# A change to a kernel

A Trainium2 kernel in Tile for eight cores. Each change is traced through the code before it is run; then its result is given, and at the end why.

## The inputs

From the reference program:

~~~python
D_MODEL = 1024
BATCH = 1
SEQ = 512
DEPTH = 2
CHUNK = 64
N_MEM = 256
SB_HEADS = 8
SB_HEAD_DIM = 64
SB_WIDTH = SB_HEADS * SB_HEAD_DIM
SB_BLOCK = 128
CV_WIDTH = D_MODEL // 2
CV_KERNEL = 31
SC_WIDTH = D_MODEL // 2
SC_KERNEL = 3
N_BRANCH = 3
OFF_SB = 0
OFF_CV = OFF_SB + 3 * SB_WIDTH
OFF_SC = OFF_CV + 2 * CV_WIDTH
OFF_GATE = OFF_SC + 3 * SC_WIDTH
IN_WIDTH = OFF_GATE + N_BRANCH * D_MODEL
XA_HEADS = 4
XA_HEAD_DIM = D_MODEL // XA_HEADS
PEER_HEADS = 8
N_KEYS = 128
N_EXPERTS = N_KEYS * N_KEYS
PEER_KEY_DIM = 128
PEER_TOPK = 16
PEER_BLOCK = 128
kernel_name = "hybrid_sb_conformer_shortconv_peer_block"
_drawn_inputs = setup_float32
def setup_float32(seed: int = 0) -> dict:
    key = jax.random.key(0)
    ks = jax.random.split(key, 24)
    f32 = jnp.float32
    nrm = lambda k, shape, s: jax.random.normal(k, shape, f32) * s
    gain = lambda k, shape: 1.0 + 0.01 * jax.random.normal(k, shape, f32)
    L, D = DEPTH, D_MODEL
    return {
        "x": jax.random.normal(ks[0], (BATCH, SEQ, D), f32),
        "mem": jax.random.normal(ks[1], (BATCH, N_MEM, D), f32),
        "norm_mix_g": gain(ks[2], (L, D)),
        "w_in": nrm(ks[3], (L, D, IN_WIDTH), D ** -0.5),
        "conv_dw_w": nrm(ks[4], (L, CV_KERNEL, CV_WIDTH), CV_KERNEL ** -0.5),
        "conv_dw_b": nrm(ks[5], (L, CV_WIDTH), 0.01),
        "conv_ln_g": gain(ks[6], (L, CV_WIDTH)),
        "conv_ln_b": nrm(ks[7], (L, CV_WIDTH), 0.01),
        "sc_w": nrm(ks[8], (L, SC_KERNEL, SC_WIDTH), SC_KERNEL ** -0.5),
        "w_branch": nrm(ks[9], (L, N_BRANCH, SB_WIDTH, D), SB_WIDTH ** -0.5),
        "b_gate": nrm(ks[10], (L, N_BRANCH * D), 0.01),
        "w_out": nrm(ks[11], (L, D, D), D ** -0.5),
        "norm_xa_g": gain(ks[12], (L, D)),
        "norm_mem_g": gain(ks[13], (L, D)),
        "xa_wq": nrm(ks[14], (L, D, D), D ** -0.5),
        "xa_wkv": nrm(ks[15], (L, D, 2 * D), D ** -0.5),
        "xa_wo": nrm(ks[16], (L, D, D), D ** -0.5),
        "norm_ffn_g": gain(ks[17], (L, D)),
        "peer_wq": nrm(ks[18], (L, D, PEER_HEADS * 2 * PEER_KEY_DIM), D ** -0.5),
        "peer_keys": nrm(ks[19], (L, PEER_HEADS, 2, N_KEYS, PEER_KEY_DIM), PEER_KEY_DIM ** -0.5),
        "peer_u": nrm(ks[20], (L, N_EXPERTS, D), D ** -0.5),
        "peer_v": nrm(ks[21], (L, N_EXPERTS, D), PEER_HEADS ** -0.5),
        "final_g": gain(ks[22], (D,)),
    }
def setup_float32(seed=0):
    import zlib
    import numpy as np
    out = dict(_drawn_inputs(seed))
    spreads = {}
    factors = {'conv_ln_g': 3.082,
     'conv_ln_b': 3.306,
     'b_gate': 3.616,
     'norm_xa_g': 5.547,
     'norm_mem_g': 4.755,
     'final_g': 31.926,
     'norm_ffn_g': 3.615}
    for name, (base, spread) in spreads.items():
        noise = np.random.default_rng([zlib.crc32(name.encode()), seed]).standard_normal(out[name].shape)
        drawn = base * np.exp(spread * noise) if base else spread * noise
        out[name] = __import__('jax').numpy.asarray(drawn.astype(out[name].dtype))
    for name, factor in factors.items():
        out[name] = (out[name] * factor).astype(out[name].dtype)
    return out
def setup_inputs():
    return {k: jnp.asarray(v).astype(jnp.bfloat16) for k, v in setup_float32(0).items()}
~~~

## The kernel

This version passes the check below. Parts that the changes do not touch are left out, as marked.

~~~python
# ... lines 1 to 4 stand in the diff
    tile_mesh_allgather_device,
    tile_mesh_alltoall_device,
    tile_mesh_reducescatter_device,
)
F32 = mybir.dt.float32
BF = mybir.dt.bfloat16
I32 = mybir.dt.int32
FH = mybir.dt.float16
# ... lines 13 to 15 left out
RG = [list(range(8))]
# ... lines 17 to 29 left out
def kernel(tc, ins, outs):
    nc = tc.nc
    V, S, G, PE, SY = nc.vector, nc.scalar, nc.gpsimd, nc.tensor, nc.sync
    es = contextlib.ExitStack()
    with es:
        sb = es.enter_context(tc.tile_pool(name="sb", bufs=1))
# ... lines 36 to 50 stand in the diff
            [
                np.eye(128, dtype=np.float32),
                -(i128[:, None] >= i128[None, :]).astype(np.float32),
                -np.ones((128, 128), np.float32),
                lt,
                (1.0 - lt) * np.float32(-1e30),
                np.full((128, 128), 1.0 / 1024, np.float32),
                np.full((128, 128), 1.0 / 512, np.float32),
# ... lines 59 to 87 stand in the diff
        for nm, rows in (("norm_mix_g", 16), ("norm_xa_g", 16), ("norm_mem_g", 16), ("norm_ffn_g", 16),
                         ("conv_ln_g", 8), ("conv_ln_b", 8), ("b_gate", 6), ("final_g", 8)):
            src = ins[nm]
            if nm == "final_g":
# ... lines 92 to 116 stand in the diff
            w = T([128, 8, 1024], BF, tag)
# ... lines 118 to 128 stand in the diff
            W["wm", l] = load_wm(l)
            W["wg", l] = load_wg(l)
        def load_mix(l):
# ... lines 132 to 153 stand in the diff
        a0 = prow_at["conv_ln_g"]
        V.tensor_scalar(hcol[:, :], pcol[:, a0:a0 + 22], 0.5, None, ALU.mult)
        def gcol(nm, l):
            o = prow_at[nm] + 8 * l
            return pcol[:, o:o + 8]
        I2 = T([128, 64], F32, "I2")
        V.tensor_tensor(I2[:, :], ident[:, 0:64], ident[:, 64:128], ALU.add)
        def build_diag(l):
            w2 = T([128, 18], F32, "w2")
            V.memset(w2[:, :], 0.0)
            S.mul(w2[0:64, 0:16], ccol[0:64, l * 31:l * 31 + 16], 0.5)
            S.mul(w2[64:128, 0:15], ccol[64:128, l * 31 + 16:l * 31 + 31], 0.5)
            o = 62 + 3 * l
            S.copy(w2[0:64, 16:17], ccol[0:64, o:o + 1])
            S.copy(w2[64:128, 16:17], ccol[64:128, o + 1:o + 2])
            S.copy(w2[0:64, 17:18], ccol[0:64, o + 2:o + 3])
            dg = T([128, 18, 64], FH, "dg")
            V.tensor_tensor(dg[:, :, :], bc(I2[:, :].unsqueeze(1), (128, 18, 64)),
# ... lines 172 to 178 stand in the diff
        def rms(gc, out, lo=None):
            sq = T([128, 8, 64], BF, "b1", 3)
            S.activation(sq[:, :, :], hT[:, :, :], AF.Square)
            hg = T([128, 8, 64], F32, "f2", 3)
            V.tensor_tensor(hg[:, :, :], hT[:, :, :], bc(gc.unsqueeze(2), (128, 8, 64)), ALU.mult)
            ms = PS([128, 64])
# ... lines 185 to 254 stand in the diff
            qT = MZ[0:64, 2560:3072]
# ... lines 256 to 301 stand in the diff
            S.activation(th[:, :], p_c[64:128, :], AF.Tanh, scale=0.5)
            ub = YG[:, 3072:3614]
            V.memset(ub[0:64, 0:30], 0.0)
            V.memset(ub[64:128, 0:14], 0.0)
# ... lines 306 to 315 stand in the diff
            S.copy(xs[64:128, :], p_x[:, :])
            p_b = PS()
            proj(p_b[:, :], wm, 320, 448)
            S.copy(xs[0:64, :], p_b[0:64, :])
            sbuf_ = T([128, 514], FH, "scb")
            V.memset(sbuf_[0:64, 0:2], 0.0)
            V.memset(sbuf_[64:128, 0:1], 0.0)
# ... lines 323 to 351 stand in the diff
                PE.matmul(p_m[:, :], lhsT=onesC, rhs=uc[:, a, :], start=a == 0, stop=a == 3)
            mean = T([128, 64], F32, "mse", 2)
            S.copy(mean[:, :], p_m[:, :])
            xc = T([128, 4, 64], F32, "f2", 3)
            V.tensor_tensor(xc[:, :, :], uc, bc(mean[:, :].unsqueeze(1), (128, 4, 64)), ALU.subtract)
            xq = T([128, 4, 64], BF, "b1", 3)
            V.tensor_tensor(xq[:, :, :], xc[:, :, :], xc[:, :, :], ALU.mult)
            p_q = PS([128, 64])
# ... lines 360 to 367 stand in the diff
            tt = T([128, 4, 64], F32, "f2", 3)
# ... lines 369 to 377 stand in the diff
                        PE.matmul(p_p[:, d, :], lhsT=wsl, rhs=Yc[:, a, n, :], start=a == 0, stop=a == 3)
# ... lines 379 to 401 stand in the diff
            w = W["wq", l]
            p_q = PS([128, 8, 64])
            for d in range(8):
                for k in range(16):
                    PE.matmul(p_q[:, d, :], lhsT=w[:, k // 2, d * 128:(d + 1) * 128], rhs=(hn, hl)[k % 2][:, k // 2, :],
                              start=k == 0, stop=k == 15)
            q = T([128, 8, 64], FH, "b1", 3)
            S.mul(q[:, :, :], p_q[:, :, :], 1.0 / 16)
# ... lines 410 to 420 left out
            V.reduce_max(nmx[:, :], p_s[:, :, :], axis=AX.X)
            V.tensor_scalar(nmx[:, :], nmx[:, :], -1.0, None, ALU.mult)
            ssum = T([128, 2], F32, "ssum")
            ex = T([128, 2, 256], F32, "f2", 3)
            for hh in range(2):
                S.activation(ex[:, hh, :], p_s[:, hh, :], AF.Exp, bias=nmx[:, hh:hh + 1], accum_out=ssum[:, hh:hh + 1])
            V.reciprocal(ssum[:, :], ssum[:, :])
# ... lines 428 to 434 stand in the diff
            aT = T([128, 4, 128], FH, "b1", 3)
            V.tensor_copy(aT[:, :, :], p_t[:, :, :])
            p_o = PS([128, 8, 64])
            for hd in range(4):
                hp, hh = hd // 2, hd % 2
                for cb in range(2):
                    for mb in range(2):
                        PE.matmul(p_o[:, 2 * hd + cb, :],
# ... lines 443 to 445 left out
            S.copy(o[:, :, :], p_o[:, :, :])
            dense(W["wo", l], o, 1.0)
            dump(f"hxa{l}", hT[:, :, :])
        def load_u(l):
            W["u", l] = [load_rows(ins["peer_u"], l, g, f"UV{g}") for g in range(4)]
        def load_v(l):
            W["v", l] = [load_rows(ins["peer_v"], l, g, f"UV{g}") for g in range(4)]
# ... lines 453 to 473 stand in the diff
                if e % 2:
                    V.tensor_copy(dst, p_t[:, :, :])
                else:
                    S.copy(dst, p_t[:, :, :])
            W["UT", l] = UT
# ... lines 479 to 485 stand in the diff
            W["kT", l] = kT
        SEGS = ((0, 1, 16, 0), (1, 2, 8, 16), (3, 2, 4, 32), (5, 11, 2, 40))
        NC_ = 62
        def peer(l):
            hn = T([128, 8, 64], FH, "b1", 3)
            rms(gcol("norm_ffn_g", l), hn[:, :, :])
            HF = T([128, 8, 8, 64], FH, "HF")
# ... lines 493 to 498 left out
            for b in range(2):
                p_q = PS([128, 8, 64])
# ... lines 501 to 506 left out
            ks = []
            for hf in range(2):
# ... lines 509 to 561 left out
                V.tensor_tensor(g3[:, 0, :].rearrange("p (a n) -> p a n", a=2), ge[:, :, :],
                                bc(gs[:, :].unsqueeze(2), (128, 2, 16)), ALU.mult)
                gT = T([128, 3, 32], F32, "gT")
                V.transpose(out=gT[:, :, :].rearrange("p a n -> p (a n)"), in_=g3[:, :, :].rearrange("p a n -> p (a n)"))
                gb = T([128, 3, 32], FH, "gb", 2)
                V.tensor_copy(gb[:, :, :], gT[:, :, :])
                dump(f"gb{l}{hf}", gb[:, :, :])
                ks.append(gb)
# ... lines 570 to 616 stand in the diff
                            zv = Z[e // 8][:, e % 8, :].rearrange("p (s t) -> p s t", t=64)[:, :, 32 * hf:32 * hf + 32]
                            PE.matmul(p_y[:, j, :], lhsT=Vt[e // 4][:, e % 4, d * 128:(d + 1) * 128], rhs=zv,
                                      start=e == 0, stop=e == 15)
                    dst = YS[:, hf, :].rearrange("p (s d t) -> p s d t", s=8, t=32)[:, :, 2 * db:2 * db + 2, :]
                    src = p_y[:, :, :].rearrange("p d (s t) -> p s d t", t=32)
                    if db % 2:
                        V.tensor_copy(dst, src)
                    else:
                        S.copy(dst, src)
                tile_mesh_reducescatter_device(tc, yr[:, hf, :], YS[:, hf, :].rearrange("p (s f) -> p s f", s=8),
                                               "R p S f -> S p f", replica_groups=RG)
# ... lines 628 to 650 stand in the diff
        V.tensor_copy(fs[:, :], p_f[:, :, :].rearrange("p a b -> p (a b)"))
        FA = T([128, 8, 512], BF, "HF")
        tile_mesh_allgather_device(tc, FA[:, :, :], fs[:, :], "R p f -> S p R f", replica_groups=RG)
        for hh in range(2):
            SY.dma_start(out=outs[0][0, :, hh * 512:(hh + 1) * 512].rearrange("(s t) d -> t s d", t=64),
                         in_=FA[64 * hh:64 * hh + 64, :, :])
~~~

## The check

Each version is built for the chip and then run in the instruction-level simulator with its race detector on. The run must end, and the outputs must be finite and agree with the reference within bounds. A version can fail by a data race, a semaphore race, a deadlock, NaN or inf, wrong values, a read of memory that it has not written, or a refusal by the build. The simulator fills memory that was never written with NaN and refuses most reads of bytes that still belong to an earlier tile. Tile gives a tile its slot at its first write; tiles of one tag take their slots in the order in which the code first writes them, while other ready work may be reordered; a deadlock over slots is found when the kernel is built.

## Change 1, to the kernel above

~~~diff
--- before.py
+++ after.py
@@ -1,4 +1,5 @@
 import contextlib
+import ml_dtypes
 import numpy as np
 from concourse import bass, mybir
 from concourse.kernels.custom_comms.mesh import (
@@ -36,15 +37,28 @@
         pp = es.enter_context(tc.tile_pool(name="pp", bufs=1, space=bass.MemoryType.PSUM))
         def T(shape, dt, tag, bufs=None):
             return sb.tile(shape, dt, name=tag, tag=tag, bufs=bufs)
-        def PS(shape=(128, 512), dt=F32, tag="ps", bufs=6):
-            return pp.tile(list(shape), dt, name=tag, tag=tag, bufs=bufs)
+        NB = {"ps": 2, "z": 4, "tp": 2}
+        def PS(shape=(128, 512), dt=F32, tag="ps", bufs=None):
+            return pp.tile(list(shape), dt, name=tag, tag=tag, bufs=NB[tag])
+        DEP = mybir.DependencyInfo(mybir.DependencyClass.Sync, mybir.DependencyReason.DATA)
+        flight = []
+        gates = []
+        def ld(out, in_, depth=3):
+            i = SY.dma_start(out=out, in_=in_).ins
+            if len(flight) >= depth:
+                tc.add_manual_dep(i, flight[-depth].name, DEP, reason="pace")
+            for g in gates:
+                tc.add_manual_dep(i, g.name, DEP, reason="gate")
+            gates.clear()
+            flight.append(i)
+        def gate(i):
+            gates.append(i.ins)
         def dump(name, ap):
             if DUMP is not None:
                 d = nc.dram_tensor("dbg_" + name, list(ap.shape), ap.dtype, kind="ExternalOutput")
                 nc.sync.dma_start(out=d[tuple(slice(None) for _ in ap.shape)], in_=ap)
         def bc(ap, shape):
             return ap.to_broadcast(list(shape))
-        pid = SY.partition_id()
         i128 = np.arange(128)
         lt = (i128[:, None] < i128[None, :]).astype(np.float32)
         cst = np.concatenate(
@@ -59,29 +73,41 @@
             ],
             axis=1,
         ).astype(np.float32)
-        cst_d = nc.inline_tensor(cst, name="cst")
+        cst_d = nc.inline_tensor(cst.astype(ml_dtypes.bfloat16), name="cst")
+        xin = T([64, 1024], BF, "f2", 3)
+        SY.dma_start(out=xin[:, :], in_=ins["x"][0, :, :])
         cons = T([128, 7, 128], BF, "cons")
-        G.dma_start(out=cons[:, :, :], in_=cst_d[:, :].rearrange("p (a b) -> p a b", b=128))
+        S.dma_start(out=cons[:, :, :], in_=cst_d[:, :].rearrange("p (a b) -> p a b", b=128))
         ident, ntri, nones, mask01, mbias, onesD, onesC = (cons[:, i, :] for i in range(7))
-        identf = T([128, 128], F32, "Yc")
+        identf = T([128, 128], F32, "ccode")
         V.tensor_copy(identf[:, :], ident)
         identh = T([128, 128], FH, "identh")
         V.tensor_copy(identh[:, :], ident)
-        sel_np = np.zeros((8, 128, 2), np.float32)
-        sel_np[:4, :, 0] = 1.0
-        sel_np[4:, :, 1] = 1.0
-        sel_d = nc.inline_tensor(sel_np, name="sel")
-        sel = T([128, 2], F32, "sel")
-        SY.dma_start(out=sel[:, :], in_=sel_d[bass.ds(pid, 1), :, :].rearrange("o p c -> (o p) c"))
         iota_i = T([128, 128], I32, "iota_i")
         G.iota(iota_i[:, :], [[1, 128]], base=0, channel_multiplier=0)
         iotaE = T([128, 128, 16], BF, "iotaE")
         G.iota(iotaE[:, :, :], [[1, 128], [0, 16]], base=0, channel_multiplier=0,
                allow_small_or_imprecise_dtypes=True)
-        mhalf = T([128, 64], F32, "mhalf")
-        V.memset(mhalf[:, :], -0.5)
-        xin = T([64, 1024], BF, "f2", 3)
-        SY.dma_start(out=xin[:, :], in_=ins["x"][0, :, :])
+        MAGIC = float(0x5F1FFFF9)
+        RC = 0.703952253
+        def rsq(out, src, scale, eps):
+            shp = list(out.shape)
+            m = T(shp, F32, "rsm")
+            y = T(shp, F32, "rsy")
+            t = T(shp, F32, "rst")
+            m, y, t = (v[tuple(slice(None) for _ in shp)] for v in (m, y, t))
+            if scale is None:
+                V.tensor_scalar(m, src, eps, None, ALU.add)
+            else:
+                V.tensor_scalar(m, src, scale, eps, ALU.mult, ALU.add)
+            V.tensor_scalar(t.bitcast(I32), m.bitcast(I32), 1, None, ALU.logical_shift_right)
+            V.tensor_scalar(y.bitcast(I32), t.bitcast(I32), -1.0, MAGIC, ALU.mult, ALU.add)
+            V.tensor_tensor(t, y, y, ALU.mult)
+            V.scalar_tensor_tensor(t, t, -1.0, m, ALU.mult, ALU.mult)
+            V.scalar_tensor_tensor(y, t, 2.38924456, y, ALU.add, ALU.mult)
+            V.tensor_tensor(t, y, y, ALU.mult)
+            V.scalar_tensor_tensor(t, t, -0.5 * RC ** 3, m, ALU.mult, ALU.mult)
+            V.scalar_tensor_tensor(out, t, 1.5 * RC, y, ALU.add, ALU.mult)
         prow = T([94, 128], BF, "cand")
         r = 0
         prow_at = {}
@@ -92,25 +118,32 @@
                 v = src[:].rearrange("(k p) -> k p", p=128)
             else:
                 v = src[:, :].rearrange("l (k p) -> (l k) p", p=128)
-            SY.dma_start(out=prow[r:r + rows, :], in_=v)
+            (SY if nm == "norm_mix_g" else S).dma_start(out=prow[r:r + rows, :], in_=v)
             prow_at[nm] = r
             r += rows
         crow = T([70, 128], BF, "cand2")
         for hf in range(2):
             cs = slice(hf * 64, hf * 64 + 64)
-            SY.dma_start(out=crow[0:62, cs], in_=ins["conv_dw_w"][:, :, :].rearrange("l k c -> (l k) c"))
-            SY.dma_start(out=crow[62:68, cs], in_=ins["sc_w"][:, :, :].rearrange("l k c -> (l k) c"))
-            SY.dma_start(out=crow[68:70, cs], in_=ins["conv_dw_b"][:, :])
+            S.dma_start(out=crow[0:62, cs], in_=ins["conv_dw_w"][:, :, :].rearrange("l k c -> (l k) c"))
+            S.dma_start(out=crow[62:68, cs], in_=ins["sc_w"][:, :, :].rearrange("l k c -> (l k) c"))
+            S.dma_start(out=crow[68:70, cs], in_=ins["conv_dw_b"][:, :])
+        pid = SY.partition_id()
+        sel_np = np.zeros((8, 128, 2), np.float32)
+        sel_np[:4, :, 0] = 1.0
+        sel_np[4:, :, 1] = 1.0
+        sel_d = nc.inline_tensor(sel_np, name="sel")
+        sel = T([128, 2], F32, "sel")
+        SY.dma_start(out=sel[:, :], in_=sel_d[bass.ds(pid, 1), :, :].rearrange("o p c -> (o p) c"))
         def load_wm(l):
             wm = T([128, 8, 512], BF, "wm")
             wsrc = ins["w_in"][l, :, 0:4096].rearrange("(k p) (g c) -> k p g c", p=128, c=512)
             for k in range(8):
-                SY.dma_start(out=wm[:, k, :].rearrange("p (g c) -> p g c", c=64),
-                             in_=wsrc[k][:, :, bass.ds(pid * 64, 64)])
+                ld(out=wm[:, k, :].rearrange("p (g c) -> p g c", c=64),
+                             in_=wsrc[k][:, :, bass.ds(pid * 64, 64)], depth=8)
             return wm
         def load_wg(l):
             wg = T([128, 8, 384], BF, "wg")
-            SY.dma_start(out=wg[:, :, :],
+            ld(out=wg[:, :, :],
                          in_=ins["w_in"][l, :, 4096:7168].rearrange("(k p) c -> p k c", p=128)[:, :, bass.ds(pid * 384, 384)])
             return wg
         def load_sq(src, tag, parts=2):
@@ -118,11 +151,11 @@
             v = src.rearrange("(k p) c -> p k c", p=128)
             st = 8 // parts
             for i in range(parts):
-                SY.dma_start(out=w[:, i * st:(i + 1) * st, :], in_=v[:, i * st:(i + 1) * st, :])
+                ld(out=w[:, i * st:(i + 1) * st, :], in_=v[:, i * st:(i + 1) * st, :])
             return w
         def load_rows(dram, l, g, tag):
             t = T([128, 4, 1024], BF, tag)
-            SY.dma_start(out=t[:, :, :], in_=dram[l, g * 512:(g + 1) * 512, :].rearrange("(a p) d -> p a d", p=128))
+            ld(out=t[:, :, :], in_=dram[l, g * 512:(g + 1) * 512, :].rearrange("(a p) d -> p a d", p=128))
             return t
         W = {}
         def load_first(l):
@@ -132,22 +165,21 @@
             wb = ins["w_branch"]
             w01 = T([128, 8, 1024], BF, "R0")
             for n in range(2):
-                SY.dma_start(out=w01[:, n * 4:n * 4 + 4, :], in_=wb[l, n, :, :].rearrange("(a p) d -> p a d", p=128))
+                ld(out=w01[:, n * 4:n * 4 + 4, :], in_=wb[l, n, :, :].rearrange("(a p) d -> p a d", p=128))
             w2 = T([128, 4, 1024], BF, "R1")
-            SY.dma_start(out=w2[:, :, :], in_=wb[l, 2, :, :].rearrange("(a p) d -> p a d", p=128))
+            ld(out=w2[:, :, :], in_=wb[l, 2, :, :].rearrange("(a p) d -> p a d", p=128))
             W["wbr", l] = (w01, w2)
             W["wout", l] = load_sq(ins["w_out"][l, :, :], "R2")
         def load_xa(l):
             W["wq", l] = load_sq(ins["xa_wq"][l, :, :], "R3")
             W["wo", l] = load_sq(ins["xa_wo"][l, :, :], "R4")
         load_first(0)
-        load_mix(0)
         pcol = T([128, 94], F32, "pcol")
-        pt = PS([128, 94], BF, "tp", 2)
+        pt = PS([128, 94], BF, "tp")
         PE.transpose(pt[:, :], prow[:, :], ident[0:94, 0:94])
         V.tensor_copy(pcol[:, :], pt[:, :])
         ccol = T([128, 70], F32, "ccol")
-        pt = PS([128, 70], BF, "tp", 2)
+        pt = PS([128, 70], BF, "tp")
         PE.transpose(pt[:, :], crow[:, :], ident[0:70, 0:70])
         V.tensor_copy(ccol[:, :], pt[:, :])
         hcol = T([128, 22], F32, "hcol")
@@ -172,7 +204,7 @@
                             bc(w2[:, :].unsqueeze(2), (128, 18, 64)), ALU.mult)
             return dg
         hT = T([128, 8, 64], F32, "hT")
-        px = PS([128, 8, 64], BF, "tp", 2)
+        px = PS([128, 8, 64], BF, "tp")
         for k in range(8):
             PE.transpose(px[:, k, :], xin[:, k * 128:(k + 1) * 128], ident[0:64, 0:64])
         V.tensor_copy(hT[:, :, :], px[:, :, :])
@@ -185,70 +217,75 @@
             for k in range(8):
                 PE.matmul(ms[:, :], lhsT=onesD, rhs=sq[:, k, :], start=k == 0, stop=k == 7)
             mse = T([128, 64], F32, "mse", 2)
-            V.tensor_scalar(mse[:, :], ms[:, :], 1e-6, None, ALU.add)
-            G.tensor_tensor(mse[:, :], mse[:, :], mhalf[:, :], ALU.pow)
+            rsq(mse[:, :], ms[:, :], None, 1e-6)
             if lo is None:
                 V.tensor_tensor(out, hg[:, :, :], bc(mse[:, :].unsqueeze(1), (128, 8, 64)), ALU.mult)
             else:
                 V.tensor_tensor(hg[:, :, :], hg[:, :, :], bc(mse[:, :].unsqueeze(1), (128, 8, 64)), ALU.mult)
                 S.copy(out, hg[:, :, :])
                 V.tensor_tensor(lo, hg[:, :, :], out, ALU.subtract)
-        mraw = T([128, 2, 1024], BF, "UT1")
-        mnat = T([128, 2, 1024], F32, "UT0")
-        SY.dma_start(out=mraw[:, :, :], in_=ins["mem"][0, :, :].rearrange("(a p) d -> p a d", p=128))
-        wkv = T([128, 2, 8, 256], BF, "UT3")
-        for l in range(2):
-            SY.dma_start(out=wkv[:, l, :, :], in_=ins["xa_wkv"][l, :, :].rearrange("(k p) c -> p k c", p=128))
-        mnT = T([128, 2, 8, 256], FH, "UT2")
-        mnL = T([128, 2, 8, 256], FH, "HF")
-        mss = T([128, 2], F32, "mss")
-        mjunk = T([128, 1024], BF, "f2", 3)
-        for a in range(2):
-            S.activation(mjunk[:, :], mraw[:, a, :], AF.Square, accum_out=mss[:, a:a + 1])
-        V.tensor_scalar(mss[:, :], mss[:, :], 1.0 / 1024, 1e-6, ALU.mult, ALU.add)
-        G.tensor_tensor(mss[:, :], mss[:, :], mhalf[:, 0:2], ALU.pow)
-        for a in range(2):
-            V.tensor_scalar(mnat[:, a, :], mraw[:, a, :], mss[:, a:a + 1], None, ALU.mult)
-        for k2 in range(4):
-            pm = PS([128, 2, 256], F32, "tp", 2)
-            for j in range(2):
-                for a in range(2):
-                    PE.transpose(pm[:, j, a * 128:(a + 1) * 128],
-                                 mnat[:, a, (2 * k2 + j) * 128:(2 * k2 + j + 1) * 128], identf[:, :])
+        KVs = T([128, 2, 2, 512], FH, "KVs")
+        MEM = {}
+        def mem_load():
+            mbuf = T([128, 4096], BF, "UT1")
+            mraw = mbuf[:, 0:2048].rearrange("p (a d) -> p a d", a=2)
+            mtmp = mbuf[:, 2048:4096].bitcast(F32).rearrange("p (b n) -> p b n", b=2)
+            mnat = T([128, 2, 1024], F32, "UT0")
+            ld(out=mraw[:, :, :], in_=ins["mem"][0, :, :].rearrange("(a p) d -> p a d", p=128))
+            wkv = T([128, 2, 8, 256], BF, "UT3")
             for l in range(2):
-                mg32 = T([128, 2, 256], F32, "f2", 3)
-                V.tensor_tensor(mg32[:, :, :], pm[:, :, :],
-                                bc(gcol("norm_mem_g", l)[:, 2 * k2:2 * k2 + 2].unsqueeze(2), (128, 2, 256)), ALU.mult)
-                S.copy(mnT[:, l, 2 * k2:2 * k2 + 2, :], mg32[:, :, :])
-                V.tensor_tensor(mnL[:, l, 2 * k2:2 * k2 + 2, :], mg32[:, :, :], mnT[:, l, 2 * k2:2 * k2 + 2, :], ALU.subtract)
-        KVs = T([128, 2, 2, 512], FH, "KVs")
-        for l in range(2):
-            pk = PS([128, 2, 256])
-            for cb in range(2):
-                for k in range(16):
-                    m = (mnT, mnL)[k // 8]
-                    PE.matmul(pk[:, cb, :], lhsT=wkv[:, l, k % 8, cb * 128:(cb + 1) * 128], rhs=m[:, l, k % 8, :],
-                              start=k == 0, stop=k == 15)
-            pv = PS([128, 2, 256])
-            for mb in range(2):
-                for k in range(16):
-                    m = (mnT, mnL)[k // 8]
-                    PE.matmul(pv[:, mb, :], lhsT=m[:, l, k % 8, mb * 128:(mb + 1) * 128], rhs=wkv[:, l, k % 8, :],
-                              start=k == 0, stop=k == 15)
-            tk = T([128, 512], F32, "f2", 3)
-            V.tensor_scalar(tk[:, :], pk[:, :, :].rearrange("p a b -> p (a b)"), sel[:, 0:1], None, ALU.mult)
-            V.scalar_tensor_tensor(tk[:, :], pv[:, :, :].rearrange("p a b -> p (a b)"), sel[:, 1:2], tk[:, :],
-                                   ALU.mult, ALU.add)
-            S.copy(KVs[:, l, 0, :], tk[:, :])
-            V.tensor_tensor(KVs[:, l, 1, :], tk[:, :], KVs[:, l, 0, :], ALU.subtract)
-        def mixer(l):
+                ld(out=wkv[:, l, :, :], in_=ins["xa_wkv"][l, :, :].rearrange("(k p) c -> p k c", p=128))
+            MEM["t"] = (mraw, mnat, wkv, mtmp)
+        def mem_kv():
+            mraw, mnat, wkv, mtmp = MEM["t"]
+            mnT = T([128, 2, 8, 256], FH, "UT2")
+            mnL = T([128, 2, 8, 256], FH, "wm")
+            mss = T([128, 2], F32, "mss")
+            mjunk = mtmp[:, 0, :].bitcast(BF)
+            for a in range(2):
+                S.activation(mjunk, mraw[:, a, :], AF.Square, accum_out=mss[:, a:a + 1])
+            rsq(mss[:, :], mss[:, :], 1.0 / 1024, 1e-6)
+            for a in range(2):
+                V.tensor_scalar(mnat[:, a, :], mraw[:, a, :], mss[:, a:a + 1], None, ALU.mult)
+            for k2 in range(4):
+                pm = PS([128, 2, 256], F32, "tp")
+                for j in range(2):
+                    for a in range(2):
+                        PE.transpose(pm[:, j, a * 128:(a + 1) * 128],
+                                     mnat[:, a, (2 * k2 + j) * 128:(2 * k2 + j + 1) * 128], identf[:, :])
+                for l in range(2):
+                    mg32 = mtmp[:, l, :].rearrange("p (j m) -> p j m", j=2)
+                    V.tensor_tensor(mg32[:, :, :], pm[:, :, :],
+                                    bc(gcol("norm_mem_g", l)[:, 2 * k2:2 * k2 + 2].unsqueeze(2), (128, 2, 256)), ALU.mult)
+                    S.copy(mnT[:, l, 2 * k2:2 * k2 + 2, :], mg32[:, :, :])
+                    V.tensor_tensor(mnL[:, l, 2 * k2:2 * k2 + 2, :], mg32[:, :, :], mnT[:, l, 2 * k2:2 * k2 + 2, :], ALU.subtract)
+            for l in range(2):
+                pk = PS([128, 2, 256], F32, "tp")
+                for cb in range(2):
+                    for k in range(16):
+                        m = (mnT, mnL)[k // 8]
+                        PE.matmul(pk[:, cb, :], lhsT=wkv[:, l, k % 8, cb * 128:(cb + 1) * 128], rhs=m[:, l, k % 8, :],
+                                  start=k == 0, stop=k == 15)
+                pv = PS([128, 2, 256], F32, "tp")
+                for mb in range(2):
+                    for k in range(16):
+                        m = (mnT, mnL)[k // 8]
+                        PE.matmul(pv[:, mb, :], lhsT=m[:, l, k % 8, mb * 128:(mb + 1) * 128], rhs=wkv[:, l, k % 8, :],
+                                  start=k == 0, stop=k == 15)
+                tk = mtmp[:, l, :]
+                V.tensor_scalar(tk[:, :], pk[:, :, :].rearrange("p a b -> p (a b)"), sel[:, 0:1], None, ALU.mult)
+                V.scalar_tensor_tensor(tk[:, :], pv[:, :, :].rearrange("p a b -> p (a b)"), sel[:, 1:2], tk[:, :],
+                                       ALU.mult, ALU.add)
+                S.copy(KVs[:, l, 0, :], tk[:, :])
+                V.tensor_tensor(KVs[:, l, 1, :], tk[:, :], KVs[:, l, 0, :], ALU.subtract)
+        def mixer(l, filler=None):
             wm, wg = W["wm", l], W["wg", l]
-            dg = build_diag(l)
             xn = T([128, 8, 64], FH, "b1", 3)
             rms(gcol("norm_mix_g", l), xn[:, :, :])
             X = T([128, 8, 8, 64], FH, "ZA")
             tile_mesh_allgather_device(tc, X[:, :, :, :].rearrange("p s k t -> p s (k t)"),
                                        xn[:, :, :].rearrange("p k t -> p (k t)"), "R p f -> S p R f", replica_groups=RG)
+            dg = build_diag(l)
             MZ = T([128, 4096], FH, "ZB")
             sp = MZ[:, 0:1280]
             at = MZ[:, 1280:2560]
@@ -256,46 +293,40 @@
             kT = MZ[0:64, 3072:3584]
             vS = MZ[:, 3584:3840]
             YG = T([128, 4096], FH, "HF")
-            Y = YG[0:64, 0:1536].rearrange("p (s n t) -> p s n t", s=8, n=3)
+            Y12 = YG[0:64, 0:1024].rearrange("p (s n t) -> p s n t", s=8, n=2)
+            Y0 = YG[0:64, 1024:1536].rearrange("p (s t) -> p s t", s=8)
+            Y12r = YG[64:128, 0:1024]
+            Y0r = YG[64:128, 1024:1536]
             GT = YG[:, 1536:3072].rearrange("p (s n t) -> p s n t", s=8, n=3)
             def proj(ps, w, lo, hi):
+                r = None
                 for k in range(8):
-                    PE.matmul(ps, lhsT=w[:, k, lo:hi], rhs=X[:, :, k, :], start=k == 0, stop=k == 7)
+                    i = PE.matmul(ps, lhsT=w[:, k, lo:hi], rhs=X[:, :, k, :], start=k == 0, stop=k == 7)
+                    r = r or i
+                return r
             p_qk = PS()
-            proj(p_qk[:, :], wm, 0, 128)
+            first = proj(p_qk[:, :], wm, 0, 128)
             S.mul(qT, p_qk[0:64, :], 0.125)
             V.tensor_copy(kT, p_qk[64:128, :])
+            gate(first)
+            if l == 0:
+                mem_load()
+                load_mix(0)
+                load_u(0)
+                load_xa(0)
+            else:
+                load_u(1)
             zs = []
             for i in range(4):
-                z = PS()
+                z = PS(tag="z")
                 PE.matmul(z[:, 128 * i:512], lhsT=kT[:, 128 * i:128 * i + 128], rhs=qT[:, 128 * i:512],
                           start=True, stop=False, skip_group_check=True)
                 zs.append(z)
             offs = [0, 512, 896, 1152]
-            for i in range(4):
+            for i in (3, 2, 1, 0):
                 n = 512 - 128 * i
                 S.activation(sp[:, offs[i]:offs[i] + n], zs[i][:, 128 * i:512], AF.Softplus)
                 V.tensor_tensor(sp[:, offs[i]:offs[i] + 128], sp[:, offs[i]:offs[i] + 128], mask01, ALU.mult)
-            p_v = PS([128, 4, 64])
-            for st in range(8):
-                for k in range(8):
-                    PE.matmul(p_v[64 * (st % 2):64 * (st % 2) + 64, st // 2, :], lhsT=X[:, st, k, :], rhs=wm[:, k, 128:192],
-                              start=k == 0, stop=k == 7)
-            V.tensor_copy(vS, p_v[:, :, :].rearrange("p a b -> p (a b)"))
-            for i in range(4):
-                PE.matmul(zs[i][:, 128 * i:128 * i + 128], lhsT=ident, rhs=mbias, start=False, stop=False,
-                          skip_group_check=True)
-                PE.matmul(zs[i][:, 128 * i:512], lhsT=ntri, rhs=sp[:, offs[i]:offs[i] + 512 - 128 * i],
-                          start=False, stop=i == 3, skip_group_check=True)
-                for j in range(i + 1, 4):
-                    PE.matmul(zs[i][:, 128 * j:512], lhsT=nones, rhs=sp[:, offs[j]:offs[j] + 512 - 128 * j],
-                              start=False, stop=j == 3, skip_group_check=True)
-                S.activation(at[:, offs[i]:offs[i] + 512 - 128 * i], zs[i][:, 128 * i:512], AF.Exp)
-            p_o = PS([64, 512])
-            for i in range(4):
-                PE.matmul(p_o[:, 128 * i:512], lhsT=vS[:, 64 * i:64 * i + 64], rhs=at[:, offs[i]:offs[i] + 512 - 128 * i],
-                          start=i == 0, stop=i == 3, skip_group_check=True)
-            V.tensor_copy(Y[:, :, 0, :], p_o[:, :].rearrange("p (s t) -> p s t", t=64))
             p_c = PS()
             proj(p_c[:, :], wm, 192, 320)
             th = T([64, 512], F32, "f2", 3)
@@ -306,10 +337,6 @@
             V.memset(ub[64:128, 526:528], 0.0)
             V.scalar_tensor_tensor(ub[0:64, 30:542], th[:, :], 1.0, p_c[0:64, :], ALU.add, ALU.mult)
             V.tensor_copy(ub[64:128, 14:526], ub[0:64, 30:542])
-            p_u = PS([64, 512])
-            for kk in range(16):
-                PE.matmul(p_u[:, :], lhsT=dg[:, kk, :], rhs=ub[:, kk:kk + 512], start=kk == 0, stop=kk == 15)
-            V.tensor_scalar(Y[:, :, 1, :], p_u[:, :].rearrange("p (s t) -> p s t", t=64), ccol[0:64, 68 + l:69 + l], None, ALU.add)
             p_x = PS([64, 512])
             proj(p_x[:, :], wm, 448, 512)
             xs = T([128, 512], FH, "b1", 3)
@@ -323,29 +350,56 @@
             V.memset(sbuf_[64:128, 513:514], 0.0)
             V.tensor_tensor(sbuf_[64:128, 1:513], xs[64:128, :], p_b[64:128, :], ALU.mult)
             V.tensor_copy(sbuf_[0:64, 2:514], sbuf_[64:128, 1:513])
+            p_u = PS([64, 512])
+            for kk in range(16):
+                PE.matmul(p_u[:, :], lhsT=dg[:, kk, :], rhs=ub[:, kk:kk + 512], start=kk == 0, stop=kk == 15)
+            V.tensor_scalar(Y12[:, :, 0, :], p_u[:, :].rearrange("p (s t) -> p s t", t=64), ccol[0:64, 68 + l:69 + l], None, ALU.add)
             p_s = PS([64, 512])
             PE.matmul(p_s[:, :], lhsT=dg[:, 16, :], rhs=sbuf_[:, 0:512], start=True, stop=False)
             PE.matmul(p_s[:, :], lhsT=dg[:, 17, :], rhs=sbuf_[:, 2:514], start=False, stop=True)
-            V.tensor_tensor(Y[:, :, 2, :], xs[0:64, :].rearrange("p (s t) -> p s t", t=64),
+            V.tensor_tensor(Y12[:, :, 1, :], xs[0:64, :].rearrange("p (s t) -> p s t", t=64),
                             p_s[:, :].rearrange("p (s t) -> p s t", t=64), ALU.mult)
+            tile_mesh_alltoall_device(tc, Y12r.rearrange("p (s f) -> p s f", s=8),
+                                      YG[0:64, 0:1024].rearrange("p (s f) -> p s f", s=8), replica_groups=RG)
+            p_v = PS([128, 4, 64])
+            for st in range(8):
+                for k in range(8):
+                    PE.matmul(p_v[64 * (st % 2):64 * (st % 2) + 64, st // 2, :], lhsT=X[:, st, k, :], rhs=wm[:, k, 128:192],
+                              start=k == 0, stop=k == 7)
+            V.tensor_copy(vS, p_v[:, :, :].rearrange("p a b -> p (a b)"))
+            for i in (3, 2, 1, 0):
+                PE.matmul(zs[i][:, 128 * i:128 * i + 128], lhsT=ident, rhs=mbias, start=False, stop=False,
+                          skip_group_check=True)
+                PE.matmul(zs[i][:, 128 * i:512], lhsT=ntri, rhs=sp[:, offs[i]:offs[i] + 512 - 128 * i],
+                          start=False, stop=i == 3, skip_group_check=True)
+                for j in range(i + 1, 4):
+                    PE.matmul(zs[i][:, 128 * j:512], lhsT=nones, rhs=sp[:, offs[j]:offs[j] + 512 - 128 * j],
+                              start=False, stop=j == 3, skip_group_check=True)
+                S.activation(at[:, offs[i]:offs[i] + 512 - 128 * i], zs[i][:, 128 * i:512], AF.Exp)
             for j in range(3):
                 p_g = PS()
                 proj(p_g[:, :], wg, j * 128, j * 128 + 128)
                 S.activation(GT[:, :, j, :], p_g[:, :].rearrange("p (s t) -> p s t", t=64), AF.Tanh,
                              bias=hcol[:, 16 + 3 * l + j:17 + 3 * l + j], scale=0.5)
-            YGr = T([128, 3072], FH, "wg")
-            Yr = YGr[0:64, 0:1536]
-            GTr = YGr[:, 1536:3072]
+            p_o = PS([64, 512])
+            for i in range(4):
+                PE.matmul(p_o[:, 128 * i:512], lhsT=vS[:, 64 * i:64 * i + 64], rhs=at[:, offs[i]:offs[i] + 512 - 128 * i],
+                          start=i == 0, stop=i == 3, skip_group_check=True)
+            V.tensor_copy(Y0, p_o[:, :].rearrange("p (s t) -> p s t", t=64))
+            GTf = T([128, 1536], FH, "wg")
+            GTr = GTf[:, :]
+            tile_mesh_alltoall_device(tc, Y0r.rearrange("p (s f) -> p s f", s=8),
+                                      YG[0:64, 1024:1536].rearrange("p (s f) -> p s f", s=8), replica_groups=RG)
             tile_mesh_alltoall_device(tc, GTr.rearrange("p (s f) -> p s f", s=8),
                                       YG[:, 1536:3072].rearrange("p (s f) -> p s f", s=8), replica_groups=RG)
-            tile_mesh_alltoall_device(tc, Yr.rearrange("p (s f) -> p s f", s=8),
-                                      YG[0:64, 0:1536].rearrange("p (s f) -> p s f", s=8), replica_groups=RG)
-            dump(f"Y{l}", YG[0:64, 0:1536])
-            dump(f"G{l}", YG[:, 1536:3072])
-            Yv = Yr.rearrange("p (a two n t) -> p a two n t", two=2, n=3, t=64)
+            if filler is not None:
+                filler()
+            KVt = load_kv(l)
+            Yv = Y12r.rearrange("p (a two n t) -> p a two n t", two=2, n=2, t=64)
+            Yw = Y0r.rearrange("p (a two t) -> p a two t", two=2, t=64)
             Yc = T([128, 4, 3, 64], FH, "Yc")
-            V.tensor_copy(Yc[0:64, :, :, :], Yv[:, :, 0, :, :])
-            V.tensor_copy(Yc[64:128, :, :, :], Yv[:, :, 1, :, :])
+            for h2 in range(2):
+                V.tensor_copy(Yc[64 * h2:64 * h2 + 64, :, 1:3, :], Yv[:, :, h2, :, :])
             uc = Yc[:, :, 1, :]
             p_m = PS([128, 64])
             for a in range(4):
@@ -360,8 +414,7 @@
             for a in range(4):
                 PE.matmul(p_q[:, :], lhsT=onesC, rhs=xq[:, a, :], start=a == 0, stop=a == 3)
             rs = T([128, 64], F32, "mse", 2)
-            V.tensor_scalar(rs[:, :], p_q[:, :], 1e-5, None, ALU.add)
-            G.tensor_tensor(rs[:, :], rs[:, :], mhalf[:, :], ALU.pow)
+            rsq(rs[:, :], p_q[:, :], None, 1e-5)
             V.tensor_tensor(xc[:, :, :], xc[:, :, :], bc(hcol[:, 4 * l:4 * l + 4].unsqueeze(2), (128, 4, 64)), ALU.mult)
             V.tensor_tensor(xc[:, :, :], xc[:, :, :], bc(rs[:, :].unsqueeze(1), (128, 4, 64)), ALU.mult)
             V.tensor_tensor(xc[:, :, :], xc[:, :, :], bc(hcol[:, 8 + 4 * l:12 + 4 * l].unsqueeze(2), (128, 4, 64)), ALU.add)
@@ -369,9 +422,8 @@
             S.activation(tt[:, :, :], xc[:, :, :], AF.Tanh)
             V.scalar_tensor_tensor(uc, tt[:, :, :], 1.0, xc[:, :, :], ALU.add, ALU.mult)
             w01, w2 = W["wbr", l]
-            m = []
-            for n in (0, 2, 1):
-                p_p = PS([128, 8, 64])
+            def branch(n):
+                p_p = PS([128, 8, 64], tag="z")
                 for d in range(8):
                     for a in range(4):
                         wsl = w01[:, n * 4 + a, d * 128:(d + 1) * 128] if n < 2 else w2[:, a, d * 128:(d + 1) * 128]
@@ -379,23 +431,32 @@
                 mm = T([128, 512], F32, "f2", 3)
                 V.scalar_tensor_tensor(mm[:, :], GTr[:, n * 512:(n + 1) * 512], 1.0,
                                        p_p[:, :, :].rearrange("p a b -> p (a b)"), ALU.add, ALU.mult)
-                m.append(mm)
-            V.tensor_tensor(m[0][:, :], m[0][:, :], m[1][:, :], ALU.add)
+                return mm
+            m2 = branch(2)
+            m1 = branch(1)
+            V.tensor_tensor(m1[:, :], m1[:, :], m2[:, :], ALU.add)
+            for h2 in range(2):
+                V.tensor_copy(Yc[64 * h2:64 * h2 + 64, :, 0, :], Yw[:, :, h2, :])
+            m0 = branch(0)
             mg = T([128, 8, 64], FH, "b1", 3)
-            V.tensor_tensor(mg[:, :, :].rearrange("p a b -> p (a b)"), m[0][:, :], m[2][:, :], ALU.add)
+            V.tensor_tensor(mg[:, :, :].rearrange("p a b -> p (a b)"), m0[:, :], m1[:, :], ALU.add)
             dense(W["wout", l], mg, 0.5)
             dump(f"hmix{l}", hT[:, :, :])
+            return KVt
         def dense(w, act, scale):
             p_h = PS([128, 8, 64])
             for d in range(8):
                 for k in range(8):
                     PE.matmul(p_h[:, d, :], lhsT=w[:, k, d * 128:(d + 1) * 128], rhs=act[:, k, :], start=k == 0, stop=k == 7)
             V.scalar_tensor_tensor(hT[:, :, :], p_h[:, :, :], scale, hT[:, :, :], ALU.mult, ALU.add)
-        def xattn(l):
+        def load_kv(l):
             KV = T([128, 8, 512], FH, "ZB")
             tile_mesh_allgather_device(tc, KV[:, :, :], KVs[:, l, 0, :], "R p f -> S p R f", replica_groups=RG)
             KL = T([128, 8, 512], FH, "ZA")
             tile_mesh_allgather_device(tc, KL[:, :, :], KVs[:, l, 1, :], "R p f -> S p R f", replica_groups=RG)
+            return KV, KL
+        def xattn(l, KVt):
+            KV, KL = KVt
             hn = T([128, 8, 64], FH, "b1", 3)
             hl = T([128, 8, 64], FH, "b1", 3)
             rms(gcol("norm_xa_g", l), hn[:, :, :], hl[:, :, :])
@@ -428,7 +489,7 @@
             a = T([128, 2, 256], FH, "b1", 3)
             for hh in range(2):
                 V.tensor_scalar(a[:, hh, :], ex[:, hh, :], ssum[:, hh:hh + 1], None, ALU.mult)
-            p_t = PS([128, 4, 128], FH, "tp", 2)
+            p_t = PS([128, 4, 128], FH)
             for hh in range(2):
                 for mb in range(2):
                     PE.transpose(p_t[:, 2 * hh + mb, :], a[:, hh, mb * 128:(mb + 1) * 128], identh[:, :])
@@ -453,21 +514,21 @@
         def load_peer(l):
             kk2 = T([128, 2, 16, 128], BF, "R1")
             kraw = kk2[:, 0, :, :]
-            SY.dma_start(out=kraw[:, :, :], in_=ins["peer_keys"][l, :, :, :, :].rearrange("h q n c -> n (h q) c"))
+            ld(out=kraw[:, :, :], in_=ins["peer_keys"][l, :, :, :, :].rearrange("h q n c -> n (h q) c"))
             W["kraw", l] = kk2
             wp = ins["peer_wq"][l, :, :].rearrange("(k p) c -> p k c", p=128)
             res = []
             for i, tag in enumerate(("R0", "R2")):
                 t = T([128, 8, 1024], BF, tag)
                 for j in range(2):
-                    SY.dma_start(out=t[:, 4 * j:4 * j + 4, :], in_=wp[:, 4 * j:4 * j + 4, i * 1024:(i + 1) * 1024])
+                    ld(out=t[:, 4 * j:4 * j + 4, :], in_=wp[:, 4 * j:4 * j + 4, i * 1024:(i + 1) * 1024])
                 res.append(t)
             W["pwq", l] = res
         def trans_u(l):
             UT = [T([128, 8, 512], BF, f"UT{g}") for g in range(4)]
             for e in range(16):
                 raw = W["u", l][e // 4]
-                p_t = PS([128, 8, 128], BF, "tp", 2)
+                p_t = PS([128, 8, 128], BF, "tp")
                 for k in range(8):
                     PE.transpose(p_t[:, k, :], raw[:, e % 4, k * 128:(k + 1) * 128], ident)
                 dst = UT[e // 4][:, :, (e % 4) * 128:(e % 4 + 1) * 128]
@@ -479,7 +540,7 @@
         def trans_k(l):
             kT = W["kraw", l][:, 1, :, :]
             for hb in range(2):
-                p_t = PS([128, 8, 128], BF, "tp", 2)
+                p_t = PS([128, 8, 128], BF, "tp")
                 for j in range(8):
                     PE.transpose(p_t[:, j, :], W["kraw", l][:, 0, 8 * hb + j, :], ident)
                 V.tensor_copy(kT[:, 8 * hb:8 * hb + 8, :], p_t[:, :, :])
@@ -570,47 +631,47 @@
             UT = W["UT", l]
             Z = [T([128, 8, 512], FH, "ZA"), T([128, 8, 512], FH, "ZB")]
             for e in range(16):
-                p_a = PS()
+                p_a = PS(tag="z")
                 for k in range(8):
                     PE.matmul(p_a[:, :], lhsT=UT[e // 4][:, k, (e % 4) * 128:(e % 4 + 1) * 128], rhs=HF[:, :, k, :],
                               start=k == 0, stop=k == 7)
                 S.activation(Z[e // 8][:, e % 8, :], p_a[:, :], AF.Gelu)
-            OH = T([128, 2, 128, 16], FH, "UT0")
-            GS = T([128, 2, 2048], FH, "UT1")
-            GR = T([128, 2, 2048], FH, "UT2")
-            YS = T([128, 2, 2048], FH, "UT3")
-            yr = T([128, 2, 256], FH, "yr")
+            OH = [T([128, 2, 128, 16], FH, "UT0"), T([128, 2, 128, 16], FH, "UT1")]
+            GS = T([128, 2, 2048], FH, "UT2")
+            GR = [T([128, 2, 2048], FH, "UT3"), T([128, 2, 2048], FH, "HF")]
+            for q4 in range(4):
+                hf, qq = q4 // 2, q4 % 2
+                gb, oh = ks[hf], OH[qq]
+                tsl = slice(16 * qq, 16 * qq + 16)
+                for j in range(2):
+                    V.tensor_tensor(oh[:, j, :, :], iotaE[:, :, :], bc(gb[:, 1 + j, tsl].unsqueeze(1), (128, 128, 16)),
+                                    ALU.is_equal)
+                V.tensor_tensor(oh[:, 0, :, :], oh[:, 0, :, :], bc(gb[:, 0, tsl].unsqueeze(1), (128, 128, 16)), ALU.mult)
+                gsv = GS[:, qq, :].rearrange("p (e t) -> p e t", t=16)
+                for t4 in range(4):
+                    p_g = PS([128, 4, 128])
+                    for j in range(4):
+                        t = t4 * 4 + j
+                        PE.matmul(p_g[:, j, :], lhsT=oh[:, 1, :, t], rhs=oh[:, 0, :, t], start=True, stop=True)
+                    dst = gsv[:, :, t4 * 4:t4 * 4 + 4]
+                    src = p_g[:, :, :].rearrange("p t e -> p e t")
+                    if t4 % 2:
+                        V.tensor_copy(dst, src)
+                    else:
+                        S.copy(dst, src)
+                tile_mesh_alltoall_device(tc, GR[hf][:, qq, :].rearrange("p (s f) -> p s f", s=8),
+                                          GS[:, qq, :].rearrange("p (s f) -> p s f", s=8), replica_groups=RG)
+                grv = GR[hf][:, qq, :].rearrange("p (s e t) -> p e s t", s=8, t=16)
+                for ec in range(2):
+                    for e in range(8):
+                        zv = Z[ec][:, e, :].rearrange("p (s t) -> p s t", t=64)[:, :, 16 * q4:16 * q4 + 16]
+                        V.tensor_tensor(zv, zv, grv[:, ec * 8 + e, :, :], ALU.mult)
+            YS = T([128, 2, 2048], FH, "UT0")
+            yr = T([128, 2, 256], FH, "scb")
+            Vt = W["v", l]
             for hf in range(2):
-                gb = ks[hf]
-                for qq in range(2):
-                    tsl = slice(16 * qq, 16 * qq + 16)
-                    for j in range(2):
-                        V.tensor_tensor(OH[:, j, :, :], iotaE[:, :, :], bc(gb[:, 1 + j, tsl].unsqueeze(1), (128, 128, 16)),
-                                        ALU.is_equal)
-                    V.tensor_tensor(OH[:, 0, :, :], OH[:, 0, :, :], bc(gb[:, 0, tsl].unsqueeze(1), (128, 128, 16)), ALU.mult)
-                    gsv = GS[:, qq, :].rearrange("p (e t) -> p e t", t=16)
-                    for t4 in range(4):
-                        p_g = PS([128, 4, 128])
-                        for j in range(4):
-                            t = t4 * 4 + j
-                            PE.matmul(p_g[:, j, :], lhsT=OH[:, 1, :, t], rhs=OH[:, 0, :, t], start=True, stop=True)
-                        dst = gsv[:, :, t4 * 4:t4 * 4 + 4]
-                        src = p_g[:, :, :].rearrange("p t e -> p e t")
-                        if t4 % 2:
-                            V.tensor_copy(dst, src)
-                        else:
-                            S.copy(dst, src)
-                    tile_mesh_alltoall_device(tc, GR[:, qq, :].rearrange("p (s f) -> p s f", s=8),
-                                              GS[:, qq, :].rearrange("p (s f) -> p s f", s=8), replica_groups=RG)
-                    grv = GR[:, qq, :].rearrange("p (s e t) -> p e s t", s=8, t=16)
-                    for ec in range(4):
-                        zt = Z[ec // 2][:, (ec % 2) * 4:(ec % 2) * 4 + 4, :].rearrange("p e (s t) -> p e s t", t=64)
-                        for e in range(4):
-                            zv = zt[:, e, :, 32 * hf + 16 * qq:32 * hf + 16 * qq + 16]
-                            V.tensor_tensor(zv, zv, grv[:, ec * 4 + e, :, :], ALU.mult)
-                Vt = W["v", l]
                 for db in range(4):
-                    p_y = PS([128, 2, 256])
+                    p_y = PS([128, 2, 256], tag="z")
                     for j in range(2):
                         d = 2 * db + j
                         for e in range(16):
@@ -628,23 +689,26 @@
                 hv = hT[:, :, 32 * hf:32 * hf + 32]
                 V.tensor_tensor(hv, hv, yr[:, hf, :].rearrange("p (d t) -> p d t", t=32), ALU.add)
             dump(f"hffn{l}", hT[:, :, :])
-        for l in range(2):
-            load_xa(l)
-            load_u(l)
-            mixer(l)
-            load_peer(l)
-            xattn(l)
-            trans_u(l)
-            load_v(l)
-            trans_k(l)
-            peer(l)
-            if l == 0:
-                load_first(1)
-                load_mix(1)
+        KV0 = mixer(0, mem_kv)
+        load_peer(0)
+        xattn(0, KV0)
+        trans_u(0)
+        load_v(0)
+        trans_k(0)
+        peer(0)
+        load_first(1)
+        load_mix(1)
+        load_xa(1)
+        KV1 = mixer(1, lambda: trans_u(1))
+        load_peer(1)
+        load_v(1)
+        xattn(1, KV1)
+        trans_k(1)
+        peer(1)
         fn = T([128, 8, 64], BF, "b1", 3)
         o = prow_at["final_g"]
         rms(pcol[:, o:o + 8], fn[:, :, :])
-        p_f = PS([128, 4, 128], BF, "tp", 2)
+        p_f = PS([128, 4, 128], BF, "tp")
         for k in range(8):
             PE.transpose(p_f[64 * (k // 4):64 * (k // 4) + 64, k % 4, :], fn[:, k, :], ident)
         fs = T([128, 512], BF, "b1", 3)
~~~

### Trace

1. Diff in order.
- Head: `ml_dtypes`, PSUM counts `NB` (ps 2, z 4, tp 2), `ld` with paced edges, `gate`.
- Constants: inline bf16 table loaded by `S.dma_start`; `identf` moves to tag "ccode"; `mhalf` goes; `rsq` is new; `pid` and `sel` move down.
- Loads go through `ld`. Memory work is split into `mem_load` and `mem_kv` on UT0 to UT3 and "wm".
- Mixer: `Y12`/`Y0` split, receive areas in YG partitions 64 to 127, z tag, reversed i, `load_kv` pulled in, `branch`.
- xattn's `p_t` moves to "ps". Peer: two OH, two GR, YS on UT0, `yr` on "scb". The driver order is new.

2. PSUM total. Two plus four plus two is 8 banks, and every tile is at most one bank: `p_t` for trans is 8*128*2 = 2048 bytes, `pm` is 2*256*4 = 2048. The old 6 plus 2 was also 8, so no third tag can have existed in the omitted lines.

3. Can two "ps" slots deadlock in the mixer? First writes run p_qk, p_c, p_x, p_b, p_u, p_s, p_v, three p_g, p_o, p_m, p_q, p_h. p_x needs p_qk read by `S.mul(qT` and `V.tensor_copy(kT`, both earlier. p_b needs p_c finished, which `V.scalar_tensor_tensor(ub[0:64, 30:542]` does earlier. p_u needs p_x, copied to xs. Each tile's last reader stands before the tile two later. In xattn, p_q, p_s, p_t, p_o: p_t needs p_q, read by `S.mul(q` and last by `V.scalar_tensor_tensor(ql`; p_o needs p_s, read by the Exp. Scoring lines in peer are left out, so their use of "ps" cannot be traced.

4. The z tag. Four `zs` stay live from their start matmul to the Exp. The next z user is `branch(2)`, after every Exp. Accumulation: each z has its own bank, starts with `start=True`, and later adds touch columns from 128*i upward, all written by the start. For i=3: columns 384:512, mbias and ntri, `stop` at once. For i=0: j=1,2,3 adds. All sp regions are written by the Softplus loop first. Reversal changes no operand.

5. Paced loads. `i` is the new DMA, and the name given is an earlier instruction. Wm: 8 loads with depth 8, none gated. wg waits on the sixth wm piece. Does any edge point to something later? `flight[-depth]` is always already issued, and `gate(first)` names a matmul traced before the next `ld`. That matmul needs X, wm and a "ps" slot, none of which waits for the gated load. For l=1, the gated load is `load_u(1)`, and wm(1) came in `load_first(1)`. The graph of these edges follows code order, so no cycle comes from it alone. The completion wait matters since the Trainium skill (DMA page) states no order between DMAs; data edges to consumers are still Tile's own.

6. Constants: `cst.astype(ml_dtypes.bfloat16)` into a BF tile on the ACT queue. The DMA page lets only the GpSimd queue cast; here both sides are bf16, so no cast. Values 1/1024, 1/512, ±1 are exact. `sel` uses `pid`, which is now set two lines earlier; load_wm is called later than both.

7. `rsq`. m = src + eps; t = m bits shifted right 1; y bits = MAGIC − t. Is integer arithmetic in fp32 harmful? The Vector page says exact only below 2^24; near 1.6e9 the spacing is 128, so the seed is off by at most a few hundred bits of 2^23, about 1e-5 to 3e-5. Next y ← y(2.38924456 − m y²), without the RC factor; then out = y(1.5RC − 0.5RC³ m y²). With y' = RC·y that is y'(1.5 − 0.5 m y'²), a correct Newton step. About 6.5e-4 squared times 1.5 gives below 1e-6. `out=mss` equal to `src` is harmless, as it is written last. Two-input forms start at partition 0. One PSUM input at most.

8. `mem_load`. mbuf 8192 bytes: mraw takes columns 0:2048, mtmp 2048:4096 as 1024 fp32, two by 512. mjunk is 1024 bf16 in mtmp row 0, then mg32 [2,256] fits 512, then tk 512. Disjoint from mraw. UT slots are 8192 each, mnat 2*1024*4 = 8192, wkv 8192, mnL 8192 in wm of 8*512*2 = 8192. mnL is first written in the filler: wm's last reader, the p_v matmul, is traced before it. `load_first(1)` takes wm after peer(0), after the pk/pv matmuls. identf's last read is in `mem_kv`, before peer could write "ccode". tp with two slots: pm rotates, pk and pv are both live and both read by `tk`, then released. Closed.

9. Receive areas. Y12 is 64 partitions, s 8, f 128; 1024 columns. Y12r lies in partitions 64:128, columns 0:1024. Does anything else touch these bytes? GT starts at 1536, ub at 3072 to 3614, Y0r at 1024:1536. None overlaps, and sources are in partitions 0:64. Yv has 4*2*2*64 = 1024; `Yc[..., 1:3, :]` gets n=0 as conv and n=1 as short conv, as branch 1 and 2 expect. Yw fills Yc index 0 before `branch(0)`; branch(2) reads only index 2. The gates: GTr at s*192 + j*64 equals (3s+j)*64, so n*512 is right. GTf takes 3072 bytes of wg's 6144 after the p_g projections read wg.

10. KV early. `load_kv(0)` follows `filler()`, so KVs is written first. KV's slot ZB holds MZ, last read by p_o; KL's ZA holds X, last read by proj of p_g. Both are traced before. For l=1, KVs from the first pass still stands. peer's Z follows xattn.

11. SBUF rotation. f2, three slots: th, xc, tt, m2, m1, m0. m1 needs xc's slot, last read by the `uc` update that precedes; m0 needs tt's, also done. b1: sq, hn, hl by first write, then q takes sq's slot. mse: mean is read before the next rms. No tile is read past its successor.

12. Peer. OH[0] takes UT0 after all p_a matmuls. GR[1] takes HF after the last HF read; GR[0] UT3; GS UT2. q4=0: Z columns 0:16; q4=2: 32:48; q4=3: 48:64, all 64 covered once per s. YS on UT0 follows OH[0]'s last matmul at q4=2. `yr` needs 1024 bytes in scb's 1028; sbuf_ of the next mixer follows the `hv` addition. GS[:, 0] rewritten at q4=2 waits for the first exchange's read, since both are tracked accesses.

13. Layer 1. load_u(1) takes UV after v(0)'s p_y reads; `trans_u(1)` writes UT0..3 after YS, OH, GS, GR; load_v(1) follows it. load_peer(1) takes R0 to R2 after the mixer's branch and dense. W keys are all set before use.

14. Weighing. No traced place ends in a fault. The riskiest new access is the exchange received into YG's own upper partitions, closed by the disjoint slices `YG[64:128, 0:1024]` and `YG[64:128, 1024:1536]`. What remains open is the unprinted peer scoring on two "ps" banks, where a slot deadlock would show at build, and builder checks on manual edges. The forecast is a pass.

Verdict before the run: it passes the check (chance of passing: 77 in 100).

### Result

The version passed the check.

## Why change 1 passed

A near version deadlocked:

~~~text
concourse.bass_interp.DeadlockException: Deadlock detected!
Tile R1_915 (needed by I-916, InstDMACopy from kernel.py::47) is waiting for a slot of tag 'R1' (without tag= or offset=, a tile's tag is its name) of pool 'sb' (bufs=1); all of that tag's slots are held by R1_234.
Tile R0_917 (needed by I-918, InstDMACopy from kernel.py::47) is waiting for a slot of tag 'R0' (without tag= or offset=, a tile's tag is its name) of pool 'sb' (bufs=1); all of that tag's slots are held by R0_231.
[cut]
~~~

From that version to this one (the hunks that bear on the fault; 2 others are left out):

~~~diff
--- before.py
+++ after.py
@@ -80,5 +80,5 @@
         S.dma_start(out=cons[:, :, :], in_=cst_d[:, :].rearrange("p (a b) -> p a b", b=128))
         ident, ntri, nones, mask01, mbias, onesD, onesC = (cons[:, i, :] for i in range(7))
-        identf = T([128, 128], F32, "Yc")
+        identf = T([128, 128], F32, "ccode")
         V.tensor_copy(identf[:, :], ident)
         identh = T([128, 128], FH, "identh")
@@ -234,13 +236,13 @@
             for l in range(2):
                 ld(out=wkv[:, l, :, :], in_=ins["xa_wkv"][l, :, :].rearrange("(k p) c -> p k c", p=128))
-            MEM["t"] = (mraw, mnat, wkv)
+            MEM["t"] = (mraw, mnat, wkv, mtmp)
         def mem_kv():
-            mraw, mnat, wkv = MEM["t"]
+            mraw, mnat, wkv, mtmp = MEM["t"]
             mnT = T([128, 2, 8, 256], FH, "UT2")
-            mnL = T([128, 2, 8, 256], FH, "HF")
+            mnL = T([128, 2, 8, 256], FH, "wm")
             mss = T([128, 2], F32, "mss")
-            mjunk = T([128, 1024], BF, "f2", 3)
+            mjunk = mtmp[:, 0, :].bitcast(BF)
             for a in range(2):
-                S.activation(mjunk[:, :], mraw[:, a, :], AF.Square, accum_out=mss[:, a:a + 1])
+                S.activation(mjunk, mraw[:, a, :], AF.Square, accum_out=mss[:, a:a + 1])
             rsq(mss[:, :], mss[:, :], 1.0 / 1024, 1e-6)
             for a in range(2):
@@ -253,5 +255,5 @@
                                      mnat[:, a, (2 * k2 + j) * 128:(2 * k2 + j + 1) * 128], identf[:, :])
                 for l in range(2):
-                    mg32 = T([128, 2, 256], F32, "f2", 3)
+                    mg32 = mtmp[:, l, :].rearrange("p (j m) -> p j m", j=2)
                     V.tensor_tensor(mg32[:, :, :], pm[:, :, :],
                                     bc(gcol("norm_mem_g", l)[:, 2 * k2:2 * k2 + 2].unsqueeze(2), (128, 2, 256)), ALU.mult)
~~~

The easiest place to break is `mem_kv`, which runs as `filler` while `YG` still holds tag "HF": `Y12r` and `Y0r` are read only by the later copies into `Yc`. The line that keeps it right is `mnL = T([128, 2, 8, 256], FH, "wm")`. The last readers of `wm` are the `p_v` matmuls, which stand before the filler.

In the near version `mnL` asked for "HF", so its first write waited for the copies into `Yc`. `Yc` waited for `identf`, which held tag "Yc" until the last `pm` transposes. Those could not run. Each `mg32` sat in one of three "f2" slots until read by a `mnL` write. The fourth `mg32` found no slot, so the second of the two reads of the second `pm` could not run, and the fourth `pm` found no "tp" bank.

With the mixer stuck, the branch matmuls never read `w01` and `w2`. That fits the message: R0_231 and R1_234 are likely those tiles, and R0_917 and R1_915 likely the loads of `load_peer(0)`. The cut message does not print the inner cycle.

The deciding rule comes from the message and the stated Tile behaviour: a slot is granted only when its holder is released. This version also moves `identf` to "ccode" and `mg32` into `mtmp`. Whether one move alone suffices is not run.

On a chip. No chip run of this version is shown, and a pass in the simulator leaves that open.

The trace in hindsight. The forecast was right. Step 8 decided it: it placed `mnL` in "wm" after the `p_v` reads and `identf` outside "Yc".

Step 3 is false in "First writes run p_qk": in the mixer `ms = PS([128, 64])` in `rms` comes first, and `rsq` reads it out, so no cycle follows. Its xattn list leaves out the same `ms` and the closing `p_h` of `dense`, also without harm. Step 6 is false in "two lines earlier": `pid` is set six lines before the load of `sel` that uses it; the order it argues from holds. Step 11's list "th, xc, tt, m2, m1, m0" omits `hg` of `rms`, which is written before `th`; it too is released.

Step 14 named the receive areas in `YG` as riskiest, while the near version broke on slots around the filler, so the real risk was closed only in passing. Step 8's "ccode" claim and the peer scoring banks rested on left-out lines. The pass settles the doubts about those banks and the manual edges for the build and simulator only.

To carry over. When a block is moved into the middle of another stage, check for each tile it first writes that the tag's holder has its last read before that point. Follow chains through single-slot tags and small rotating tags, since the message may name only downstream waiters.
